# A change to a kernel

A Trainium2 kernel in raw Bass. Each change is traced through the code before it is run; then its result is given, and at the end why.

## The inputs

From the reference program:

~~~python
D_MODEL = 1024
BATCH = 1
SEQ = 512
DEPTH = 1
HEAD_DIM = 64
N_HEADS = D_MODEL // HEAD_DIM
MIX_WIDTH = N_HEADS * HEAD_DIM
N_HEADS_MOBA = N_HEADS // 4
N_HEADS_SB = N_HEADS // 4
N_HEADS_DIL = N_HEADS - N_HEADS_MOBA - N_HEADS_SB
MOBA_BLOCK = 256
MOBA_TOPK = 3
MOBA_QCHUNK = 32
SB_QBLOCK = 128
DIL_CONFIGS = ((128, 1), (512, 4), (2048, 16))
N_GROUPS = 4
EXPERTS_PER_GROUP = 4
MOE_TOPK = 2
D_EXPERT = D_MODEL // 4
NORM_EPS = 1e-6
NEG_INF = -1e30
kernel_name = "hymba_moba_stickbreak_dilated_hmoe"
_drawn_inputs = setup_inputs
def setup_inputs(seed: int = 0) -> dict:
    key = jax.random.key(seed)
    ks = jax.random.split(key, 16)
    f32 = jnp.float32
    D = D_MODEL
    def nrm(k, shape, scale):
        return jax.random.normal(k, shape, f32) * scale
    return {
        "x": nrm(ks[0], (BATCH, SEQ, D), 1.0),
        "ln1_g": 1.0 + nrm(ks[1], (DEPTH, D), 0.02),
        "w_in": nrm(ks[2], (DEPTH, D, 3 * MIX_WIDTH), D ** -0.5),
        "mix_norm_g": 1.0 + nrm(ks[3], (DEPTH, MIX_WIDTH), 0.02),
        "w_out": nrm(ks[4], (DEPTH, MIX_WIDTH, D), MIX_WIDTH ** -0.5),
        "ln2_g": 1.0 + nrm(ks[5], (DEPTH, D), 0.02),
        "w_group_router": nrm(ks[6], (DEPTH, D, N_GROUPS), D ** -0.5),
        "b_group_router": nrm(ks[7], (DEPTH, N_GROUPS), 0.01),
        "w_expert_router": nrm(ks[8], (DEPTH, N_GROUPS, D, EXPERTS_PER_GROUP), D ** -0.5),
        "b_expert_router": nrm(ks[9], (DEPTH, N_GROUPS, EXPERTS_PER_GROUP), 0.01),
        "w_gate": nrm(ks[10], (DEPTH, N_GROUPS, EXPERTS_PER_GROUP, D, D_EXPERT), D ** -0.5),
        "w_up": nrm(ks[11], (DEPTH, N_GROUPS, EXPERTS_PER_GROUP, D, D_EXPERT), D ** -0.5),
        "w_down": nrm(ks[12], (DEPTH, N_GROUPS, EXPERTS_PER_GROUP, D_EXPERT, D), D_EXPERT ** -0.5),
        "final_norm_g": 1.0 + nrm(ks[13], (D,), 0.02),
    }
def setup_inputs(seed=0):
    import zlib
    import numpy as np
    out = dict(_drawn_inputs(seed))
    spreads = {}
    factors = {'mix_norm_g': 3.708,
     'ln2_g': 3.196,
     'b_group_router': 8.0,
     'b_expert_router': 7.798,
     'final_norm_g': 2.746}
    for name, (base, spread) in spreads.items():
        noise = np.random.default_rng([zlib.crc32(name.encode()), seed]).standard_normal(out[name].shape)
        drawn = base * np.exp(spread * noise) if base else spread * noise
        out[name] = __import__('jax').numpy.asarray(drawn.astype(out[name].dtype))
    for name, factor in factors.items():
        out[name] = (out[name] * factor).astype(out[name].dtype)
    return out
~~~

## The kernel

This version passes the check below. Parts that the changes do not touch are left out, as marked.

~~~python
import concourse.bass as bass
from concourse import mybir
from contextlib import ExitStack
P = 128
SEQ, D = 512, 1024
HEADS, HD = 16, 64
TILES = SEQ // P
KC = D // P
PAIRS = HEADS // 2
SOFT_PAIRS = 6
GROUPS, PER_GROUP = 4, 4
EXPERTS = GROUPS * PER_GROUP
DE = D // 4
RC = DE // P
ROUTES = GROUPS + EXPERTS
TOPK = 2
SLOT_TURNS = SEQ // P
EPS = 1e-6
NEG = -1e30
UNITS = 2 * TILES
SETS = 4
EXPERT_TURNS = EXPERTS // SETS
WORDS = KC * 2 * DE + RC * D
COLS = SLOT_TURNS * EXPERTS
BIG = 1 << 20
SLOPES = [2.0 ** (-8.0 * (i + 1) / 4) for i in range(4)] + [2.0 ** (-8.0 * (i + 1) / 8) for i in range(8)]
MIX_GROUPS = [(0, 2), (2, 6), (6, 8)]
class Tally:
    def __init__(self, eng, sem):
        self.eng, self.sem, self.n, self.offset = eng, sem, 0, None
    def now(self):
        return self.n if self.offset is None else self.offset + self.n
    def mark(self, ins):
        ins.then_inc(self.sem, 1)
        self.n += 1
        return self.now()
    def wait(self, value=None):
        self.eng.wait_ge(self.sem, self.now() if value is None else value)
    def step(self, ins):
        self.mark(ins)
        self.wait()
    def enter(self, turn, per):
        self.first, self.per, self.offset = self.n, per, turn * per
    def leave(self, turns):
        assert self.n - self.first == self.per, (self.n - self.first, self.per)
        self.n, self.offset = self.first + turns * self.per, None
def decoder_layer(nc, x, gain1, w_qkv, gain_mix, w_out, gain2, w_route, b_route, w_expert, gain_final, out):
    F32, I32 = mybir.dt.float32, mybir.dt.int32
    U32 = mybir.dt.uint32
    ALU, ACT = mybir.AluOpType, mybir.ActivationFunctionType
    ctx = ExitStack()
    with ctx:
        def sb(name, shape, dt=F32):
            return ctx.enter_context(nc.sbuf_tensor(name, shape, dt))
        def sem(name):
            return ctx.enter_context(nc.semaphore(name))
        x_rows = sb("x_rows", [P, TILES, D])
# ... lines 58 to 60 left out
        wo = mixer_w[:, :].rearrange("p (c n) -> p c n", c=PAIRS)
        attn = sb("attn", [P, WORDS])
        o_all = sb("o_all", [P, PAIRS, SEQ])
        wide = sb("wide", [P, 2 * TILES * SEQ])
        at = [0]
        def part(region, words):
            at[0] += words
            return region[:, at[0] - words:at[0]]
        prob = part(attn, 4 * SEQ).rearrange("p (r n) -> p r n", r=4)
        qT, kT = part(attn, SEQ), part(attn, SEQ)
        v_tok = part(attn, SEQ).rearrange("p (j d) -> p j d", j=TILES)
        bias = part(attn, 2 * SEQ).rearrange("p (a n) -> p a n", a=2)
        log_count = part(attn, 2 * SEQ).rearrange("p (a n) -> p a n", a=2)
        neg_dist = part(attn, SEQ)
        assert at[0] <= WORDS
        probT = wide[:, :].rearrange("p (a j q) -> p a j q", a=2, j=TILES)
        SB_W = [SEQ - P * j for j in range(TILES)]
        SB_AT = [sum(SB_W[:j]) for j in range(TILES)]
        sb_n = sum(SB_W)
        vT = sb("vT", [P, SEQ])
        soft = [wide[:, a * sb_n:(a + 1) * sb_n] for a in range(2)]
        stick = [wide[:, 2 * sb_n:3 * sb_n], attn[:, 0:sb_n]]
        h_rows = o_all[:, :, :].rearrange("p c t -> p (c t)").rearrange("p (t d) -> p t d", t=TILES)
        h2_rows = wide[:, :].rearrange("p (t d) -> p t d", t=TILES)
        ident, ones = sb("ident", [P, P]), sb("ones", [P, P])
        neg_tri, neg_ones, before = sb("neg_tri", [P, P]), sb("neg_ones", [P, P]), sb("before", [P, P])
        slope = sb("slope", [P, 2 * SOFT_PAIRS])
        dist_i = wide[:, 0:SEQ].bitcast(I32)
        mod_i = wide[:, SEQ:2 * SEQ].bitcast(I32)
        hits, count = wide[:, 2 * SEQ:3 * SEQ], wide[:, 3 * SEQ:4 * SEQ]
        gain_m = sb("gain_m", [P, PAIRS])
        wr = sb("wr", [P, KC, ROUTES])
        br = sb("br", [1, ROUTES])
        ss = sb("ss", [P, TILES])
        var, rs, nt = sb("var", [P, TILES]), sb("rs", [P, TILES]), sb("nt", [P, TILES])
# ... lines 96 to 122 left out
        with ExitStack() as projecting:
            def split(name, shape):
                return [projecting.enter_context(nc.sbuf_tensor(f"{name}_{part}", shape, mybir.dt.float32r))
                        for part in ("high", "low")]
            hT = split("hT", [P, KC, SEQ])
            w_even, w_odd = split("w_even", [P, KC, P]), split("w_odd", [P, KC, P])
            w_raw = projecting.enter_context(nc.sbuf_tensor("w_raw", [P, 2, KC, P], F32))
# ... lines 130 to 147 left out
        bank = [ctx.enter_context(nc.psum_tensor(f"bank{i}", [P, 512], F32)) for i in range(8)]
        S, T, O_BANK, PQ, PK, PV = bank[0:2], bank[2:4], bank[4], bank[5], bank[6], bank[7]
        h2_dram = nc.dram_tensor("h2_dram", [SEQ, D], F32).ap()
        y_dram = nc.dram_tensor("y_dram", [SEQ * TOPK, D], F32).ap()
        x_in, gain_in, small_in = [sem(f"x_in{t}") for t in range(TILES)], sem("gain_in"), sem("small_in")
# ... lines 153 to 155 left out
        wo_in, hT_high = sem("wo_in"), sem("hT_high")
# ... lines 157 to 161 left out
        q_done, k_done, v_done = sem("q_done"), sem("k_done"), sem("v_done")
        qk_ready, vT_ready, v_turned, v_ready = sem("qk_ready"), sem("vT_ready"), sem("v_turned"), sem("v_ready")
        score_done, biased, exp_done, normed = sem("score_done"), sem("biased"), sem("exp_done"), sem("normed")
        prob_turned, probT_ready, pv_done, o_ready = sem("prob_turned"), sem("probT_ready"), sem("pv_done"), sem("o_ready")
        z_done, abs_done, ln_done, soft_ready = sem("z_done"), sem("abs_done"), sem("ln_done"), sem("soft_ready")
        stick_sum, stick_exp, stick_ready = sem("stick_sum"), sem("stick_exp"), sem("stick_ready")
        sq_ready, sq_summed, root_ready, y_ready = sem("sq_ready"), sem("sq_summed"), sem("root_ready"), sem("y_ready")
        root_in = sem("root_in")
        mixed, x1_ready, h2_ready, h2_stored = sem("mixed"), sem("x1_ready"), sem("h2_ready"), sem("h2_stored")
        turned2, h2T_ready, routed, logits_ready = sem("turned2"), sem("h2T_ready"), sem("routed"), sem("logits_ready")
# ... lines 172 to 182 left out
        def _(sp):
            for t in range(TILES):
                sp.dma_start(x_rows[:, t, :], x[t * P:(t + 1) * P, :]).then_inc(x_in[t], 16)
            sp.dma_start(gain_row[:, :], gain1.partition_broadcast(P)).then_inc(gain_in, 16)
            def load_w(n, w):
                sp.dma_start(w_whole[w], w_qkv[n, :, w * KC * P:(w + 1) * KC * P]
                             .rearrange("p (c m) -> p c m", c=KC)).then_inc(w_in[w], 16)
# ... lines 190 to 192 left out
            load_w(0, 2)
            sp.dma_start(gain_m[:, :], gain_mix).then_inc(small_in, 16)
            sp.dma_start(wr[:, :, :], w_route.rearrange("p (c n) -> p c n", c=KC)).then_inc(small_in, 16)
            sp.dma_start(br[:, :], b_route).then_inc(small_in, 16)
            sp.dma_start(wo, w_out.rearrange("p (c n) -> p c n", c=PAIRS)).then_inc(wo_in, 16)
            sp.dma_start(sets[0], w_expert[0]).then_inc(expert_in[0], 16)
            sp.wait_ge(rows_ready, TILES)
            sp.dma_start(gain_row[:, :], gain2.partition_broadcast(P)).then_inc(gain_in, 16)
            with sp.Fori(1, PAIRS) as n:
# ... lines 202 to 206 left out
                load_w(n, 2)
            sp.wait_ge(v_done, PAIRS)
            sp.dma_start(sets[1], w_expert[1]).then_inc(expert_in[1], 16)
            sp.wait_ge(mixed, TILES * 2)
            sp.dma_start(sets[2], w_expert[2]).then_inc(expert_in[2], 16)
            sp.dma_start(sets[3], w_expert[3]).then_inc(expert_in[3], 16)
            for t in range(TILES):
# ... lines 214 to 278 left out
            def gather(it, b):
                own.step(pool.tensor_copy(gather_at[:, b:b + 1], slot_of[:, bass.ds(it * SETS + b, 1)]))
                if not isinstance(it, int):
                    pool.tensor_tensor(pool_tick[:, b:b + 1], ones[0:1, 0:1], ones[0:1, 0:1], ALU.add)
                pool.indirect_dma_start(out=x_slot[:, b, :], out_offset=None, in_=h2_dram,
                                        in_offset=bass.IndirectOffsetOnAxis(ap=gather_at[:, b:b + 1].bitcast(U32), axis=0),
                                        bounds_check=last_token, oob_is_err=False).then_inc(gathered[b], 16)
            def scatter(it, b):
                pool.wait_ge(y0_copied, it * SETS + b + 1)
                pool.wait_ge(y1_copied, it * SETS + b + 1)
                own.step(pool.tensor_copy(scatter_at[:, b:b + 1], slot_to[:, bass.ds(it * SETS + b, 1)]))
                pool.tensor_tensor(pool_tick[:, SETS + b:SETS + b + 1], ones[0:1, 0:1], ones[0:1, 0:1], ALU.add)
                pool.indirect_dma_start(out=y_dram, out_offset=bass.IndirectOffsetOnAxis(ap=scatter_at[:, b:b + 1].bitcast(U32), axis=0),
                                        in_=y_slot[:, b, :], in_offset=None,
                                        bounds_check=last_row, oob_is_err=False).then_inc(scattered[b], 16)
# ... lines 294 to 302 left out
        def _(pe):
# ... lines 304 to 311 left out
            def project(n, w, dst, done):
                pe.wait_ge(w_low[w], n + 1)
                terms = ((0, 0), (1, 0), (0, 1))
                for c in range(KC):
                    for k, (of_w, of_h) in enumerate(terms):
                        mm = pe.matmul(dst[:, :], w_split[w][of_w][:, c, :], hT[of_h][:, c, :],
                                       start=(c + k == 0), stop=(c == KC - 1 and k == 2))
                mm.then_inc(done, 1)
            def turn_v(n):
                pe.wait_ge(vT_ready, n + 1)
                for j in range(TILES):
                    mm = pe.transpose(PV[:, j * P:(j + 1) * P], vT[:, j * P:(j + 1) * P], ident[:, :])
                mm.then_inc(v_turned, 1)
# ... lines 325 to 327 left out
            def scores(n, u):
                a, i = divmod(u, TILES)
                w = (i + 1) * P
                if u >= 2:
                    pe.wait_ge(biased, n * UNITS + (u - 1))
                h = slice(a * HD, (a + 1) * HD)
                pe.matmul(S[u % 2][:, 0:w], qT[h, i * P:w], kT[h, 0:w], start=True, stop=True).then_inc(score_done, 1)
            def turn(n, u):
                a, i = divmod(u, TILES)
                pe.wait_ge(normed, n * UNITS + (u + 1))
                if u >= 2:
                    pe.wait_ge(probT_ready, n * UNITS + (u - 1))
                for j in range(i + 1):
                    mm = pe.transpose(T[u % 2][:, j * P:(j + 1) * P], prob[:, u % 4, j * P:(j + 1) * P], ident[:, :])
                mm.then_inc(prob_turned, 1)
            def values(n, a, src, ready):
                ready()
                pe.wait_ge(v_ready, n + 1)
                if a == 0:
                    pe.wait_ge(o_ready, n + 1)
                for j in range(TILES):
                    mm = pe.matmul(O_BANK[a * HD:(a + 1) * HD, j * P:SEQ], v_tok[:, j, a * HD:(a + 1) * HD], src(j),
                                   start=(j == 0), stop=(j == TILES - 1), skip_group_check=True)
                mm.then_inc(pv_done, 1)
            with pe.Fori(0, SOFT_PAIRS) as n:
                pe.wait_ge(qk_ready, 2 * n + 2)
                for u in range(UNITS):
                    scores(n, u)
# ... lines 356 to 361 left out
                    if u == 6:
                        values(n, 0, lambda j: probT[:, 0, j, j * P:SEQ],
                               lambda: pe.wait_ge(probT_ready, n * UNITS + TILES))
                project(n + 1, 0, PQ, q_done)
                turn(n, UNITS - 2)
                project(n + 1, 1, PK, k_done)
                turn(n, UNITS - 1)
                values(n, 1, lambda j: probT[:, 1, j, j * P:SEQ],
                       lambda: pe.wait_ge(probT_ready, n * UNITS + UNITS))
            Z = bank[0:4]
            def stick_z(n, a):
                g = 2 * (n - SOFT_PAIRS) + a
                h = slice(a * HD, (a + 1) * HD)
                for j in reversed(range(TILES)):
                    if g >= 1:
                        pe.wait_ge(stick_exp, (g - 1) * TILES + TILES - j)
                    pe.matmul(Z[j][:, 0:SB_W[j]], kT[h, j * P:(j + 1) * P], qT[h, j * P:SEQ], start=True, stop=False,
                              skip_group_check=True).then_inc(z_done, 1)
            def stick_tail(n, a):
                g = 2 * (n - SOFT_PAIRS) + a
                for j in reversed(range(TILES)):
                    pe.wait_ge(soft_ready, g * TILES + TILES - j)
                    for jj in reversed(range(j, TILES)):
                        mm = pe.matmul(Z[j][:, (jj - j) * P:SB_W[j]], (neg_tri if jj == j else neg_ones)[:, :],
                                       soft[a][:, SB_AT[jj]:SB_AT[jj] + SB_W[jj]], start=False, stop=(jj == j),
                                       skip_group_check=True)
                    mm.then_inc(stick_sum, 1)
            for n in range(SOFT_PAIRS, PAIRS):
                g = 2 * (n - SOFT_PAIRS)
                pe.wait_ge(qk_ready, 2 * n + 2)
                stick_z(n, 0)
                project(n, 2, PV, v_done)
                stick_tail(n, 0)
                turn_v(n)
                stick_z(n, 1)
                if n + 1 < PAIRS:
                    project(n + 1, 0, PQ, q_done)
                    project(n + 1, 1, PK, k_done)
                for a in range(2):
                    if a == 1:
                        stick_tail(n, 1)
                    values(n, a, lambda j, a=a: stick[a][:, SB_AT[j]:SB_AT[j] + SB_W[j]],
                           lambda a=a, g=g: pe.wait_ge(stick_ready, (g + a + 1) * TILES))
            for g, (lo, hi) in enumerate(MIX_GROUPS):
                for n in range(lo, hi):
                    pe.wait_ge(sq_ready, n + 1)
                    mm = pe.matmul(bank[g][:, :], ones[:, :], probT[:, n // TILES, n % TILES, :], start=(n == lo), stop=(n == hi - 1))
                mm.then_inc(sq_summed, 1)
            def turn_h2(t):
                pe.wait_ge(h2_ready, t + 1)
                for c in range(KC):
                    if c % 4 == 0 and t:
                        pe.wait_ge(h2T_ready, 2 * t - 1 + c // 4)
                    mm = pe.transpose(S[c // 4][:, (c % 4) * P:(c % 4 + 1) * P], h2_rows[:, t, c * P:(c + 1) * P], ident[:, :])
                    if c % 4 == 3:
                        mm.then_inc(turned2, 1)
            def route(t):
                o = bank[2][:, t * ROUTES:(t + 1) * ROUTES]
                pe.matmul(o, ones[0:1, :], br[:, :], start=True, stop=False)
                for c in range(KC):
                    if c % 4 == 0:
                        pe.wait_ge(h2T_ready, 2 * t + 1 + c // 4)
                    mm = pe.matmul(o, h2T[:, t % 2, c, :], wr[:, c, :], start=False, stop=(c == KC - 1))
                mm.then_inc(routed, 1)
            pe.wait_ge(wo_in, 16)
            pe.wait_ge(small_in, 48)
            pe.wait_ge(y_ready, PAIRS)
            for t in range(TILES):
                for half in range(2):
                    m = 2 * t + half
                    if m >= 2:
                        pe.wait_ge(x1_ready, m - 1)
                    for n in range(PAIRS):
                        mm = pe.matmul(bank[4 + m % 2][:, :], o_all[:, n, t * P:(t + 1) * P], wo[:, n, half * 512:(half + 1) * 512],
                                       start=(n == 0), stop=(n == PAIRS - 1))
                    mm.then_inc(mixed, 1)
                    if t and half == 0:
                        turn_h2(t - 1)
                if t:
                    route(t - 1)
            turn_h2(TILES - 1)
            route(TILES - 1)
            pe.wait_ge(member_ready, 1)
# ... lines 445 to 458 left out
            XT, GU, AT, Y = bank[0:2], bank[2:4], bank[4], bank[5:7]
            def turn_rows(it, b):
                pe.wait_ge(gathered[b], it * 16 + 16)
                for c in range(KC):
                    if c % 4 == 0 and not (isinstance(it, int) and it + b == 0):
                        pe.wait_ge(xT_ready, it * (2 * SETS) + 2 * b - 1 + c // 4)
                    mm = pe.transpose(XT[c // 4][:, (c % 4) * P:(c % 4 + 1) * P], x_slot[:, b, c * P:(c + 1) * P], ident[:, :])
                mm.then_inc(xT_done, 1)
            def gate_up(it, b, half):
                w = sets[b][:, 0:KC * 2 * DE].rearrange("p (c f) -> p c f", c=KC)
                if half == 0:
                    pe.wait_ge(expert_in[b], it * 16 + 16)
                    if not (isinstance(it, int) and b < 2):
                        pe.wait_ge(act_ready, it * SETS + b - 1)
                pe.wait_ge(xT_ready, it * (2 * SETS) + 2 * b + half + 1)
                for c in range(half * 4, half * 4 + 4):
                    mm = pe.matmul(GU[b % 2][:, :], xT[:, b % 2, c, :], w[:, c, :], start=(c == 0), stop=(c == KC - 1))
                if half:
                    mm.then_inc(gu_done, 1)
            def turn_act(it, b):
                pe.wait_ge(act_ready, it * SETS + b + 1)
                for c in range(RC):
                    mm = pe.transpose(AT[:, c * P:(c + 1) * P], act_t[:, 3, c * P:(c + 1) * P], ident[:, :])
                mm.then_inc(actT_done, 1)
            def down(it, b):
                w = sets[b][:, KC * 2 * DE:].rearrange("p (c d) -> p c d", c=RC)
                pe.wait_ge(actT_ready, it * SETS + b + 1)
                for half in range(2):
                    if not (isinstance(it, int) and it * SETS + b == 0):
                        pe.wait_ge((y0_copied, y1_copied)[half], it * SETS + b)
                    for c in range(RC):
                        mm = pe.matmul(Y[half][:, :], actT[:, b % 2, c, :], w[:, c, half * 512:(half + 1) * 512],
                                       start=(c == 0), stop=(c == RC - 1))
                    mm.then_inc(y_done, 1)
            def expert_step(it, b, first=False):
                before = (it, b - 1) if b else (it - 1, SETS - 1)
                gate_up(it, b, 0)
                if not first:
                    turn_act(*before)
                gate_up(it, b, 1)
                turn_rows(*((it, b + 1) if b + 1 < SETS else (it + 1, 0)))
                if not first:
                    down(*before)
# ... lines 502 to 513 left out
        def _(act):
            own = Tally(act, act_own)
            act.preload_act_table_set("natural_log_exp_and_others")
            def root(v, r, wait, done):
                wait()
                own.step(act.activation(r, v, ACT.Ln))
                act.activation(r, r, ACT.Exp, scale=-0.5).then_inc(done, 1)
            for t in range(TILES):
                act.wait_ge(x_in[t], 16)
                act.activation(h_rows[:, t, :], x_rows[:, t, :], ACT.Square, accum_out=ss[:, t:t + 1]).then_inc(squares_done, 1)
            root(var[:, :], rs[:, :], lambda: act.wait_ge(root_in, 1), root_ready)
            def split_high(n, w):
                act.wait_ge(w_in[w], n * 16 + 16)
                if w == 2:
                    act.wait_ge(q_done, n + 1)
                elif not isinstance(n, int) or n:
                    act.wait_ge((v_done, k_done)[w], n)
                act.activation(w_split[w][0][:, :, :], w_whole[w], ACT.Copy).then_inc(w_high[w], 1)
            split_high(0, 0)
            split_high(0, 1)
            for c in range(KC):
                act.wait_ge(turned, c + 1)
                act.activation(hT[0][:, c, :], S[c % 2][:, :], ACT.Copy).then_inc(hT_high, 1)
            act.wait_ge(count_ready, 1)
            act.activation(log_count[:, 1, :], count, ACT.Ln).then_inc(count_ready, 1)
            def evac_q(n):
                act.wait_ge(q_done, n + 1)
                act.activation(qT, PQ[:, :], ACT.Copy, scale=HD ** -0.5).then_inc(qk_ready, 1)
            def evac_k(n):
                act.wait_ge(k_done, n + 1)
                act.activation(kT, PK[:, :], ACT.Copy).then_inc(qk_ready, 1)
            evac_q(0)
            split_high(0, 2)
            evac_k(0)
            def exponent(n, u):
                a, i = divmod(u, TILES)
                w = (i + 1) * P
                act.wait_ge(biased, n * UNITS + (u + 1))
                act.activation(prob[:, u % 4, 0:w], prob[:, u % 4, 0:w], ACT.Exp, bias=neg_max[:, u:u + 1], scale=-1.0,
                               accum_out=den[:, u:u + 1]).then_inc(exp_done, 1)
            def store_T(n, u):
                a, i = divmod(u, TILES)
                act.wait_ge(prob_turned, n * UNITS + (u + 1))
                act.activation(probT[:, a, 0:i + 1, i * P:(i + 1) * P],
                               T[u % 2][:, 0:(i + 1) * P].rearrange("p (j q) -> p j q", q=P), ACT.Copy).then_inc(probT_ready, 1)
            with act.Fori(0, SOFT_PAIRS) as n:
                for u in range(UNITS):
                    exponent(n, u)
                    if u >= 2:
                        store_T(n, u - 2)
                    if u in (4, 5):
                        split_high(n + 1, u - 4)
                evac_q(n + 1)
                split_high(n + 1, 2)
                store_T(n, UNITS - 2)
                evac_k(n + 1)
                store_T(n, UNITS - 1)
            for n in range(SOFT_PAIRS, PAIRS):
                for a in range(2):
                    g = 2 * (n - SOFT_PAIRS) + a
                    for j in reversed(range(TILES)):
                        cols = stick[a][:, SB_AT[j]:SB_AT[j] + SB_W[j]]
                        act.wait_ge(z_done, g * TILES + TILES - j)
                        if g >= 2:
                            act.wait_ge(pv_done, 2 * SOFT_PAIRS + g - 1)
                        own.step(act.activation(cols, bank[j][:, 0:SB_W[j]], ACT.Abs))
                        own.step(act.activation(cols, cols, ACT.Exp, scale=-1.0))
                        act.activation(cols, cols, ACT.Ln, bias=1.0).then_inc(ln_done, 1)
                    for j in reversed(range(TILES)):
                        cols = stick[a][:, SB_AT[j]:SB_AT[j] + SB_W[j]]
                        act.wait_ge(stick_sum, g * TILES + TILES - j)
                        act.activation(cols, bank[j][:, 0:SB_W[j]], ACT.Exp).then_inc(stick_exp, 1)
                    if a == 0 and n + 1 < PAIRS:
                        split_high(n + 1, 0)
                        split_high(n + 1, 1)
                    if a == 1 and n + 1 < PAIRS:
                        evac_q(n + 1)
                        split_high(n + 1, 2)
                        evac_k(n + 1)
            for n in range(PAIRS):
                act.wait_ge(o_ready, n + 2)
                if n == 0:
                    act.wait_ge(pv_done, 2 * PAIRS)
                act.activation(probT[:, n // TILES, n % TILES, :], o_all[:, n, :], ACT.Square).then_inc(sq_ready, 1)
            for g in range(3):
                root((kT, qT, bias[:, 0, :])[g], prob[:, g, :],
                     lambda g=g: act.wait_ge(root_in, 2 + g), root_ready)
            def evac_h2T(t):
                for half in range(2):
                    act.wait_ge(turned2, 2 * t + half + 1)
                    act.activation(h2T[:, t % 2, 4 * half:4 * half + 4, :],
                                   bank[half][:, :].rearrange("p (c s) -> p c s", c=4), ACT.Copy).then_inc(h2T_ready, 1)
            for t in range(TILES):
                act.wait_ge(x1_ready, 2 * t + 2)
                act.activation(h2_rows[:, t, :], x_rows[:, t, :], ACT.Square, accum_out=ss[:, t:t + 1]).then_inc(squares_done, 1)
                root(var[:, t:t + 1], rs[:, t:t + 1], lambda: act.wait_ge(root_in, 5 + t), root_ready)
                if t:
                    evac_h2T(t - 1)
# ... lines 612 to 621 left out
            def evac_xT(it, b):
                act.wait_ge(xT_done, it * SETS + b + 1)
                for half in range(2):
                    act.activation(xT[:, b % 2, 4 * half:4 * half + 4, :],
                                   bank[half][:, :].rearrange("p (c s) -> p c s", c=4), ACT.Copy).then_inc(xT_ready, 1)
            def silu_exp(it, b):
                act.wait_ge(gu_done, it * SETS + b + 1)
                if not (isinstance(it, int) and it * SETS + b == 0):
                    act.wait_ge(act_ready, it * SETS + b)
                act.activation(act_t[:, 0, :], bank[2 + b % 2][:, 0:DE], ACT.Exp, scale=-1.0).then_inc(sig_ready, 1)
            def evac_actT(it, b):
                act.wait_ge(actT_done, it * SETS + b + 1)
                act.activation(actT[:, b % 2, :, :], bank[4][:, 0:DE].rearrange("p (c s) -> p c s", c=RC),
                               ACT.Copy).then_inc(actT_ready, 1)
            def evac_y0(it, b):
                act.wait_ge(y_done, it * (2 * SETS) + 2 * b + 1)
                if not isinstance(it, int):
                    act.wait_ge(scattered[b], it * 16)
                act.activation(y_slot[:, b, 0:512], bank[5][:, :], ACT.Copy).then_inc(y0_copied, 1)
            def expert_step(it, b, first=False):
                before = (it, b - 1) if b else (it - 1, SETS - 1)
                if not first:
                    evac_actT(*before)
                silu_exp(it, b)
                evac_xT(*((it, b + 1) if b + 1 < SETS else (it + 1, 0)))
                if not first:
                    evac_y0(*before)
# ... lines 649 to 662 left out
        def _(dve):
            own = Tally(dve, dve_own)
            roots = [0]
            def variance(v, total, n):
                dve.tensor_scalar(v, total, 1.0 / n, EPS, ALU.mult, ALU.add).then_inc(root_in, 1)
            def refine(v, r, tmp):
                roots[0] += 1
                dve.wait_ge(root_ready, roots[0])
                own.step(dve.tensor_tensor(tmp, r, r, ALU.mult))
                own.step(dve.tensor_tensor(tmp, tmp, v, ALU.mult))
                own.step(dve.tensor_scalar(tmp, tmp, -0.5, 1.5, ALU.mult, ALU.add))
                own.step(dve.tensor_tensor(r, r, tmp, ALU.mult))
# ... lines 675 to 682 left out
            def split_low(n, w):
                high, low = w_split[w]
                dve.wait_ge(w_high[w], n + 1)
                dve.tensor_tensor(low[:, :, :], w_whole[w], high[:, :, :].bitcast(F32), ALU.subtract).then_inc(w_low[w], 1)
# ... lines 687 to 703 left out
            def evac_vT(n):
                dve.wait_ge(v_done, n + 1)
                dve.tensor_copy(vT[:, :], PV[:, :]).then_inc(vT_ready, 1)
            def evac_v(n):
                dve.wait_ge(v_turned, n + 1)
                dve.tensor_copy(v_tok[:, :, :], PV[:, :].rearrange("p (j d) -> p j d", j=TILES)).then_inc(v_ready, 1)
            def bias_scores(n, u):
                a, i = divmod(u, TILES)
                w = (i + 1) * P
                dve.wait_ge(score_done, n * UNITS + (u + 1))
                dve.memset(dve_tick[:, u:u + 1], 0.0)
                dve.tensor_tensor_reduce(out=prob[:, u % 4, 0:w], in0=S[u % 2][:, 0:w], in1=bias[:, a, SEQ - w:SEQ],
                                         scale=-1.0, scalar=3e38, op0=ALU.add, op1=ALU.min,
                                         accum_out=neg_max[:, u:u + 1]).then_inc(biased, 1)
            def normalise(n, u):
                a, i = divmod(u, TILES)
                w = (i + 1) * P
                dve.wait_ge(exp_done, n * UNITS + (u + 1))
                own.step(dve.reciprocal(rden[:, u:u + 1], den[:, u:u + 1]))
                dve.tensor_scalar(prob[:, u % 4, 0:w], prob[:, u % 4, 0:w], rden[:, u:u + 1], None, ALU.mult).then_inc(normed, 1)
            def evac_o(n):
                dve.wait_ge(pv_done, 2 * n + 2)
                if isinstance(n, int):
                    dst = o_all[:, n, :]
                else:
                    dst = o_all[:, bass.ds(n, 1), :].rearrange("p a t -> p (a t)")
                dve.tensor_copy(dst, O_BANK[:, :]).then_inc(o_ready, 1)
            with dve.Fori(0, SOFT_PAIRS) as n:
                own.enter(n, 2 + UNITS)
# ... lines 733 to 749 left out
                split_low(n + 1, 2)
                evac_o(n)
            own.leave(SOFT_PAIRS)
            for n in range(SOFT_PAIRS, PAIRS):
                for a in range(2):
                    g = 2 * (n - SOFT_PAIRS) + a
                    for j in reversed(range(TILES)):
# ... lines 757 to 760 left out
                        diag = soft[a][:, SB_AT[j]:SB_AT[j] + P]
                        dve.tensor_tensor(diag, diag, before[:, :], ALU.mult).then_inc(soft_ready, 1)
                    if a == 0:
                        evac_vT(n)
                        evac_v(n)
                        if n + 1 < PAIRS:
                            split_low(n + 1, 0)
                            split_low(n + 1, 1)
                if n + 1 < PAIRS:
                    split_low(n + 1, 2)
                evac_o(n)
            dve.wait_ge(small_in, 48)
            for g, (lo, hi) in enumerate(MIX_GROUPS):
                v = (kT, qT, bias[:, 0, :])[g]
                dve.wait_ge(sq_summed, g + 1)
                variance(v, bank[g][:, :], (hi - lo) * P)
                dve.wait_ge(root_in, 2 + g)
                refine(v, prob[:, g, :], bias[:, 1, :])
                for n in range(lo, hi):
                    dve.scalar_tensor_tensor(out=o_all[:, n, :], in0=o_all[:, n, :], scalar=gain_m[:, n:n + 1],
                                             in1=prob[:, g, :], op0=ALU.mult, op1=ALU.mult).then_inc(y_ready, 1)
            for t in range(TILES):
                for half in range(2):
                    cols = x_rows[:, t, half * 512:(half + 1) * 512]
                    dve.wait_ge(mixed, 2 * t + half + 1)
                    dve.tensor_tensor(cols, bank[4 + half][:, :], cols, ALU.add).then_inc(x1_ready, 1)
                dve.wait_ge(squares_done, TILES + t + 1)
                variance(var[:, t:t + 1], ss[:, t:t + 1], D)
                dve.wait_ge(root_in, 5 + t)
                refine(var[:, t:t + 1], rs[:, t:t + 1], nt[:, t:t + 1])
                dve.wait_ge(gain_in, 32)
                dve.scalar_tensor_tensor(out=h2_rows[:, t, :], in0=x_rows[:, t, :], scalar=rs[:, t:t + 1], in1=gain_row[:, :],
                                         op0=ALU.mult, op1=ALU.mult).then_inc(h2_ready, 1)
            def best(lo):
                for t in range(lo, lo + TILES):
                    own.mark(dve.max(out=top[:, t, :], in_=pad[:, t, :]))
                own.wait()
                for t in range(lo, lo + TILES):
                    own.mark(dve.max_index(out=top_i[:, t, :], in_max=top[:, t, :], in_values=pad[:, t, :]))
                own.wait()
                own.step(dve.tensor_copy(idx_f[:, lo:lo + TILES, :], top_i[:, lo:lo + TILES, 0:2]))
# ... lines 802 to 806 left out
            best(0)
            dve.tensor_scalar(gsm[:, 0, :], top[:, 0:TILES, 0], -1.0, None, ALU.mult).then_inc(gate_in, 1)
            own.step(dve.tensor_tensor(pick[:, :, :], iota[:, 0:GROUPS].unsqueeze(1).to_broadcast([P, TILES, GROUPS]),
                                       idx_f[:, 0:TILES, 0:1].to_broadcast([P, TILES, GROUPS]), ALU.is_equal))
# ... lines 811 to 869 left out
            def swiglu(it, b):
                gu = bank[2 + b % 2]
                dve.wait_ge(sig_ready, it * SETS + b + 1)
                own.step(dve.tensor_scalar(act_t[:, 1, :], act_t[:, 0, :], 1.0, None, ALU.add))
                own.step(dve.reciprocal(act_t[:, 1, :], act_t[:, 1, :]))
                own.step(dve.tensor_tensor(act_t[:, 2, :], gu[:, 0:DE], act_t[:, 1, :], ALU.mult))
                dve.tensor_tensor(act_t[:, 3, :], gu[:, DE:2 * DE], act_t[:, 2, :], ALU.mult).then_inc(act_ready, 1)
            def evac_y1(it, b):
                dve.wait_ge(y_done, it * (2 * SETS) + 2 * b + 2)
                if not isinstance(it, int):
                    dve.wait_ge(scattered[b], it * 16)
                dve.tensor_copy(y_slot[:, b, 512:1024], bank[6][:, :]).then_inc(y1_copied, 1)
            def expert_step(it, b, first=False):
                swiglu(it, b)
                if not first:
                    evac_y1(*((it, b - 1) if b else (it - 1, SETS - 1)))
# ... lines 886 to 910 left out
def kernel(x, ln1_g, w_in, mix_norm_g, w_out, ln2_g, w_group_router, b_group_router, w_expert_router,
# ... lines 912 to 936 left out
    args = [nc.dram_tensor(n, a.shape, mybir.dt.float32, kind="ExternalInput").ap() for n, a in arrays.items()]
    out = nc.dram_tensor("out", (SEQ, D), mybir.dt.float32, kind="ExternalOutput").ap()
# ... lines 939 to 942 left out
~~~

## The check

Each version is built for the chip and then run in the instruction-level simulator with its race detector on. The run must end, and the outputs must be finite and agree with the reference within bounds. A version can fail by a data race, a semaphore race, a deadlock, NaN or inf, wrong values, a read of memory that it has not written, or a refusal by the build. The simulator fills memory that was never written with NaN and refuses most reads of bytes that still belong to an earlier tile.

## Change 1, to the kernel above

~~~diff
--- before.py
+++ after.py
@@ -25,6 +25,9 @@
 BIG = 1 << 20
 SLOPES = [2.0 ** (-8.0 * (i + 1) / 4) for i in range(4)] + [2.0 ** (-8.0 * (i + 1) / 8) for i in range(8)]
 MIX_GROUPS = [(0, 2), (2, 6), (6, 8)]
+MIX_STEPS = [(g, t, half) for g in range(3) for t in range(TILES) for half in range(2)]
+MIX_BANKS = [5 + m % 2 if m < 4 * TILES else 3 + m % 4 for m in range(6 * TILES)]
+FILLS = [0, 3, 8, 11, 4 * TILES]
 class Tally:
     def __init__(self, eng, sem):
         self.eng, self.sem, self.n, self.offset = eng, sem, 0, None
@@ -78,6 +81,7 @@
         SB_AT = [sum(SB_W[:j]) for j in range(TILES)]
         sb_n = sum(SB_W)
         vT = sb("vT", [P, SEQ])
+        squares = [bias[:, 0, :], bias[:, 1, :], log_count[:, 0, :], log_count[:, 1, :]]
         soft = [wide[:, a * sb_n:(a + 1) * sb_n] for a in range(2)]
         stick = [wide[:, 2 * sb_n:3 * sb_n], attn[:, 0:sb_n]]
         h_rows = o_all[:, :, :].rearrange("p c t -> p (c t)").rearrange("p (t d) -> p t d", t=TILES)
@@ -89,6 +93,7 @@
         mod_i = wide[:, SEQ:2 * SEQ].bitcast(I32)
         hits, count = wide[:, 2 * SEQ:3 * SEQ], wide[:, 3 * SEQ:4 * SEQ]
         gain_m = sb("gain_m", [P, PAIRS])
+        mix_var, mix_root, mix_tmp = (sb(n, [P, 3 * TILES]) for n in ("mix_var", "mix_root", "mix_tmp"))
         wr = sb("wr", [P, KC, ROUTES])
         br = sb("br", [1, ROUTES])
         ss = sb("ss", [P, TILES])
@@ -165,7 +170,7 @@
         prob_turned, probT_ready, pv_done, o_ready = sem("prob_turned"), sem("probT_ready"), sem("pv_done"), sem("o_ready")
         z_done, abs_done, ln_done, soft_ready = sem("z_done"), sem("abs_done"), sem("ln_done"), sem("soft_ready")
         stick_sum, stick_exp, stick_ready = sem("stick_sum"), sem("stick_exp"), sem("stick_ready")
-        sq_ready, sq_summed, root_ready, y_ready = sem("sq_ready"), sem("sq_summed"), sem("root_ready"), sem("y_ready")
+        sq_ready, sq_summed, root_ready, wo_scaled = sem("sq_ready"), sem("sq_summed"), sem("root_ready"), sem("wo_scaled")
         root_in = sem("root_in")
         mixed, x1_ready, h2_ready, h2_stored = sem("mixed"), sem("x1_ready"), sem("h2_ready"), sem("h2_stored")
         turned2, h2T_ready, routed, logits_ready = sem("turned2"), sem("h2T_ready"), sem("routed"), sem("logits_ready")
@@ -207,7 +212,7 @@
                 load_w(n, 2)
             sp.wait_ge(v_done, PAIRS)
             sp.dma_start(sets[1], w_expert[1]).then_inc(expert_in[1], 16)
-            sp.wait_ge(mixed, TILES * 2)
+            sp.wait_ge(mixed, len(MIX_STEPS))
             sp.dma_start(sets[2], w_expert[2]).then_inc(expert_in[2], 16)
             sp.dma_start(sets[3], w_expert[3]).then_inc(expert_in[3], 16)
             for t in range(TILES):
@@ -386,27 +391,64 @@
                                        soft[a][:, SB_AT[jj]:SB_AT[jj] + SB_W[jj]], start=False, stop=(jj == j),
                                        skip_group_check=True)
                     mm.then_inc(stick_sum, 1)
-            for n in range(SOFT_PAIRS, PAIRS):
-                g = 2 * (n - SOFT_PAIRS)
-                pe.wait_ge(qk_ready, 2 * n + 2)
-                stick_z(n, 0)
-                project(n, 2, PV, v_done)
-                stick_tail(n, 0)
-                turn_v(n)
-                stick_z(n, 1)
-                if n + 1 < PAIRS:
-                    project(n + 1, 0, PQ, q_done)
-                    project(n + 1, 1, PK, k_done)
-                for a in range(2):
-                    if a == 1:
-                        stick_tail(n, 1)
-                    values(n, a, lambda j, a=a: stick[a][:, SB_AT[j]:SB_AT[j] + SB_W[j]],
-                           lambda a=a, g=g: pe.wait_ge(stick_ready, (g + a + 1) * TILES))
-            for g, (lo, hi) in enumerate(MIX_GROUPS):
+            def sum_squares(lo, hi):
                 for n in range(lo, hi):
+                    g = [n < high for _, high in MIX_GROUPS].index(True)
                     pe.wait_ge(sq_ready, n + 1)
-                    mm = pe.matmul(bank[g][:, :], ones[:, :], probT[:, n // TILES, n % TILES, :], start=(n == lo), stop=(n == hi - 1))
-                mm.then_inc(sq_summed, 1)
+                    for t in range(TILES):
+                        mm = pe.matmul(PV[:, g * TILES + t:g * TILES + t + 1], squares[n % 4][:, t * P:(t + 1) * P], ones[:, 0:1],
+                                       start=(n == MIX_GROUPS[g][0]), stop=(n + 1 == MIX_GROUPS[g][1]), skip_group_check=True)
+                    mm.then_inc(sq_summed, 1)
+            def mix(first, end):
+                for m in range(first, end):
+                    g, t, half = MIX_STEPS[m]
+                    bank_users = [i for i in range(m) if MIX_BANKS[i] == MIX_BANKS[m]]
+                    if bank_users:
+                        pe.wait_ge(x1_ready, bank_users[-1] + 1)
+                    elif MIX_BANKS[m] == 4:
+                        pe.wait_ge(o_ready, PAIRS + 1)
+                    lo, hi = MIX_GROUPS[g]
+                    if t + half == 0:
+                        pe.wait_ge(wo_scaled, hi)
+                        pe.wait_ge(o_ready, hi + 1)
+                    for n in range(lo, hi):
+                        mm = pe.matmul(bank[MIX_BANKS[m]][:, :], o_all[:, n, t * P:(t + 1) * P], wo[:, n, half * 512:(half + 1) * 512],
+                                       start=(n == lo), stop=(n == hi - 1))
+                    mm.then_inc(mixed, 1)
+            def stick_values(n, a):
+                values(n, a, lambda j: stick[a][:, SB_AT[j]:SB_AT[j] + SB_W[j]],
+                       lambda: pe.wait_ge(stick_ready, (2 * (n - SOFT_PAIRS) + a + 1) * TILES))
+            n = SOFT_PAIRS
+            pe.wait_ge(qk_ready, 2 * n + 2)
+            stick_z(n, 0)
+            project(n, 2, PV, v_done)
+            stick_tail(n, 0)
+            turn_v(n)
+            stick_z(n, 1)
+            project(n + 1, 0, PQ, q_done)
+            pe.wait_ge(v_ready, n + 1)
+            sum_squares(0, SOFT_PAIRS)
+            project(n + 1, 1, PK, k_done)
+            stick_values(n, 0)
+            stick_tail(n, 1)
+            stick_values(n, 1)
+            n += 1
+            pe.wait_ge(qk_ready, 2 * n + 2)
+            stick_z(n, 0)
+            pe.wait_ge(root_in, 3)
+            project(n, 2, PV, v_done)
+            mix(FILLS[0], FILLS[1])
+            stick_tail(n, 0)
+            turn_v(n)
+            stick_z(n, 1)
+            mix(FILLS[1], FILLS[2])
+            stick_values(n, 0)
+            stick_tail(n, 1)
+            mix(FILLS[2], FILLS[3])
+            stick_values(n, 1)
+            mix(FILLS[3], FILLS[4])
+            pe.wait_ge(v_ready, PAIRS)
+            sum_squares(SOFT_PAIRS, PAIRS)
             def turn_h2(t):
                 pe.wait_ge(h2_ready, t + 1)
                 for c in range(KC):
@@ -423,21 +465,12 @@
                         pe.wait_ge(h2T_ready, 2 * t + 1 + c // 4)
                     mm = pe.matmul(o, h2T[:, t % 2, c, :], wr[:, c, :], start=False, stop=(c == KC - 1))
                 mm.then_inc(routed, 1)
-            pe.wait_ge(wo_in, 16)
             pe.wait_ge(small_in, 48)
-            pe.wait_ge(y_ready, PAIRS)
-            for t in range(TILES):
-                for half in range(2):
-                    m = 2 * t + half
-                    if m >= 2:
-                        pe.wait_ge(x1_ready, m - 1)
-                    for n in range(PAIRS):
-                        mm = pe.matmul(bank[4 + m % 2][:, :], o_all[:, n, t * P:(t + 1) * P], wo[:, n, half * 512:(half + 1) * 512],
-                                       start=(n == 0), stop=(n == PAIRS - 1))
-                    mm.then_inc(mixed, 1)
-                    if t and half == 0:
-                        turn_h2(t - 1)
+            first = FILLS[-1]
+            for t in range(TILES):
+                mix(first + 2 * t, first + 2 * t + 2)
                 if t:
+                    turn_h2(t - 1)
                     route(t - 1)
             turn_h2(TILES - 1)
             route(TILES - 1)
@@ -545,6 +578,12 @@
             evac_q(0)
             split_high(0, 2)
             evac_k(0)
+            def scale_wo(n):
+                if isinstance(n, int):
+                    rows = wo[:, n, :]
+                else:
+                    rows = wo[:, bass.ds(n, 1), :].rearrange("p a d -> p (a d)")
+                act.activation(rows, rows, ACT.Copy, scale=gain_m[:, bass.ds(n, 1)]).then_inc(wo_scaled, 1)
             def exponent(n, u):
                 a, i = divmod(u, TILES)
                 w = (i + 1) * P
@@ -563,11 +602,20 @@
                         store_T(n, u - 2)
                     if u in (4, 5):
                         split_high(n + 1, u - 4)
+                    if u == 6:
+                        act.wait_ge(wo_in, 16)
+                        act.wait_ge(small_in, 48)
+                        scale_wo(n)
                 evac_q(n + 1)
                 split_high(n + 1, 2)
                 store_T(n, UNITS - 2)
                 evac_k(n + 1)
                 store_T(n, UNITS - 1)
+            def square(n):
+                act.wait_ge(o_ready, n + 2)
+                if n >= 4:
+                    act.wait_ge(sq_summed, n - 3)
+                act.activation(squares[n % 4], o_all[:, n, :], ACT.Square).then_inc(sq_ready, 1)
             for n in range(SOFT_PAIRS, PAIRS):
                 for a in range(2):
                     g = 2 * (n - SOFT_PAIRS) + a
@@ -583,28 +631,31 @@
                         cols = stick[a][:, SB_AT[j]:SB_AT[j] + SB_W[j]]
                         act.wait_ge(stick_sum, g * TILES + TILES - j)
                         act.activation(cols, bank[j][:, 0:SB_W[j]], ACT.Exp).then_inc(stick_exp, 1)
-                    if a == 0 and n + 1 < PAIRS:
+                    if a == 0 and n == SOFT_PAIRS:
                         split_high(n + 1, 0)
                         split_high(n + 1, 1)
-                    if a == 1 and n + 1 < PAIRS:
+                        for k in range(4):
+                            square(k)
+                        scale_wo(SOFT_PAIRS)
+                        scale_wo(SOFT_PAIRS + 1)
+                    if a == 0 and n > SOFT_PAIRS:
+                        square(SOFT_PAIRS)
+                    if a == 1 and n == SOFT_PAIRS:
                         evac_q(n + 1)
                         split_high(n + 1, 2)
                         evac_k(n + 1)
-            for n in range(PAIRS):
-                act.wait_ge(o_ready, n + 2)
-                if n == 0:
-                    act.wait_ge(pv_done, 2 * PAIRS)
-                act.activation(probT[:, n // TILES, n % TILES, :], o_all[:, n, :], ACT.Square).then_inc(sq_ready, 1)
-            for g in range(3):
-                root((kT, qT, bias[:, 0, :])[g], prob[:, g, :],
-                     lambda g=g: act.wait_ge(root_in, 2 + g), root_ready)
+                        for k in range(4, SOFT_PAIRS):
+                            square(k)
+                        root(mix_var[:, 0:2 * TILES], mix_root[:, 0:2 * TILES], lambda: act.wait_ge(root_in, 3), root_ready)
+            square(PAIRS - 1)
+            root(mix_var[:, 2 * TILES:], mix_root[:, 2 * TILES:], lambda: act.wait_ge(root_in, 4), root_ready)
             def evac_h2T(t):
                 for half in range(2):
                     act.wait_ge(turned2, 2 * t + half + 1)
                     act.activation(h2T[:, t % 2, 4 * half:4 * half + 4, :],
                                    bank[half][:, :].rearrange("p (c s) -> p c s", c=4), ACT.Copy).then_inc(h2T_ready, 1)
             for t in range(TILES):
-                act.wait_ge(x1_ready, 2 * t + 2)
+                act.wait_ge(x1_ready, FILLS[-1] + 2 * t + 2)
                 act.activation(h2_rows[:, t, :], x_rows[:, t, :], ACT.Square, accum_out=ss[:, t:t + 1]).then_inc(squares_done, 1)
                 root(var[:, t:t + 1], rs[:, t:t + 1], lambda: act.wait_ge(root_in, 5 + t), root_ready)
                 if t:
@@ -750,6 +801,15 @@
                 split_low(n + 1, 2)
                 evac_o(n)
             own.leave(SOFT_PAIRS)
+            def add_mixed(first, end):
+                for m in range(first, end):
+                    g, t, half = MIX_STEPS[m]
+                    cols = x_rows[:, t, half * 512:(half + 1) * 512]
+                    dve.wait_ge(mixed, m + 1)
+                    if m >= 2 * TILES:
+                        dve.wait_ge(x1_ready, m + 1 - 2 * TILES)
+                    dve.scalar_tensor_tensor(out=cols, in0=bank[MIX_BANKS[m]][:, :], scalar=mix_root[:, g * TILES + t:g * TILES + t + 1],
+                                             in1=cols, op0=ALU.mult, op1=ALU.add).then_inc(x1_ready, 1)
             for n in range(SOFT_PAIRS, PAIRS):
                 for a in range(2):
                     g = 2 * (n - SOFT_PAIRS) + a
@@ -762,28 +822,32 @@
                         dve.tensor_tensor(diag, diag, before[:, :], ALU.mult).then_inc(soft_ready, 1)
                     if a == 0:
                         evac_vT(n)
-                        evac_v(n)
                         if n + 1 < PAIRS:
+                            evac_v(n)
                             split_low(n + 1, 0)
                             split_low(n + 1, 1)
-                if n + 1 < PAIRS:
+                        else:
+                            add_mixed(FILLS[0], FILLS[1])
+                            evac_v(n)
+                if n == SOFT_PAIRS:
                     split_low(n + 1, 2)
-                evac_o(n)
-            dve.wait_ge(small_in, 48)
-            for g, (lo, hi) in enumerate(MIX_GROUPS):
-                v = (kT, qT, bias[:, 0, :])[g]
-                dve.wait_ge(sq_summed, g + 1)
-                variance(v, bank[g][:, :], (hi - lo) * P)
-                dve.wait_ge(root_in, 2 + g)
-                refine(v, prob[:, g, :], bias[:, 1, :])
-                for n in range(lo, hi):
-                    dve.scalar_tensor_tensor(out=o_all[:, n, :], in0=o_all[:, n, :], scalar=gain_m[:, n:n + 1],
-                                             in1=prob[:, g, :], op0=ALU.mult, op1=ALU.mult).then_inc(y_ready, 1)
-            for t in range(TILES):
-                for half in range(2):
-                    cols = x_rows[:, t, half * 512:(half + 1) * 512]
-                    dve.wait_ge(mixed, 2 * t + half + 1)
-                    dve.tensor_tensor(cols, bank[4 + half][:, :], cols, ALU.add).then_inc(x1_ready, 1)
+                    dve.wait_ge(sq_summed, SOFT_PAIRS)
+                    for g, (lo, hi) in enumerate(MIX_GROUPS[0:2]):
+                        cols = slice(g * TILES, (g + 1) * TILES)
+                        variance(mix_var[:, cols], PV[:, cols], (hi - lo) * P)
+                    dve.wait_ge(root_in, 3)
+                    refine(mix_var[:, 0:2 * TILES], mix_root[:, 0:2 * TILES], mix_tmp[:, 0:2 * TILES])
+                    evac_o(n)
+            add_mixed(FILLS[1], FILLS[3])
+            evac_o(PAIRS - 1)
+            add_mixed(FILLS[3], FILLS[4])
+            dve.wait_ge(sq_summed, PAIRS)
+            cols = slice(2 * TILES, 3 * TILES)
+            variance(mix_var[:, cols], PV[:, cols], (PAIRS - SOFT_PAIRS) * P)
+            dve.wait_ge(root_in, 4)
+            refine(mix_var[:, cols], mix_root[:, cols], mix_tmp[:, cols])
+            for t in range(TILES):
+                add_mixed(FILLS[-1] + 2 * t, FILLS[-1] + 2 * t + 2)
                 dve.wait_ge(squares_done, TILES + t + 1)
                 variance(var[:, t:t + 1], ss[:, t:t + 1], D)
                 dve.wait_ge(root_in, 5 + t)
~~~

### Trace

1. The hunks in order.
 - Constants `MIX_STEPS` (24 triples), `MIX_BANKS` (banks 5, 6 for m<16, then 3..6) and `FILLS` = [0, 3, 8, 11, 16].
 - `squares`: four 512-word views over `bias` and `log_count` in `attn`.
 - `mix_var`, `mix_root`, `mix_tmp`: three [128, 12] F32 tiles.
 - Semaphore `y_ready` is replaced by `wo_scaled`.
 - SP waits `mixed` at 24 instead of 8 before sets 2 and 3.
 - PE: the stick loop is unrolled for pairs 6 and 7. `sum_squares` writes columns of PV (bank 7), and `mix` writes banks 3..6. The old `sq_ready` loop and the old mixing loop go, with their waits on `wo_in` and `y_ready`.
 - ACT: adds `scale_wo` (in place on `wo`) and `square`, moves `root` for the groups, and changes the `x1_ready` count.
 - DVE: adds `add_mixed`, the group variances from PV and a reordered `evac_o`. The old normalising block goes.

2. Where do `squares` lie? `attn` holds prob 0:2048, qT to 2560, kT to 3072, v_tok to 3584, bias 3584:4608, log_count 4608:5632. `stick[1]` is `attn[:, 0:1280]`, so it does not meet them. The last reader of `bias` is `bias_scores(5, 7)`. ACT waits `biased` up to 48 in `exponent(5, 7)` before any `square`, so the first four overwrites come after that reader. The builder of `bias` from `log_count` is left out; `own.enter(n, 2 + UNITS)` suggests two counted steps for it, but the lines cannot be checked.

3. Is `wo` complete before `scale_wo`? At u == 6 ACT runs `act.wait_ge(wo_in, 16)` and `act.wait_ge(small_in, 48)`. Three DMAs of 16 make 48, so both `wo` and `gain_m` have fully landed. `rows` is one pair's 1024 columns, and the scale is a [128, 1] pointer, which ScalarE takes as a per-partition operand. PE later waits `wo_scaled` at `hi`, which also replaces its removed `wo_in` wait. Closed.

4. PV in the first stick pair. PE issues `turn_v(6)`, `stick_z(6, 1)`, `project(7, 0, PQ, q_done)`, then `pe.wait_ge(v_ready, n + 1)` at 7. The DVE copy `evac_v(6)` has finished reading bank 7 by then, so no collision with the `sum_squares` columns arises there.

5. Can `sum_squares(0, SOFT_PAIRS)` run to its end? It loops n = 0..5, each with `pe.wait_ge(sq_ready, n + 1)`, so it needs `sq_ready` values 1..6. The printed lines increment that semaphore only in `square`, on ACT.

6. ACT order for n = 6, a = 0. The Abs/Exp/Ln loop waits `z_done` 1..4. The Exp loop waits `stick_sum` 1..4, given by `stick_tail(6, 0)`, which PE has already issued. Then come `split_high(7, 0)` and `split_high(7, 1)`: the first waits `v_done` 7, from `project(6, 2, PV, v_done)`, and the second waits `k_done` 7, from the soft loop's last projection. Then `for k in range(4): square(k)` runs; `o_ready` is needed at 2..5 and is supplied by `evac_o` of pairs 0..3. `sq_ready` reaches 4. Then `scale_wo(6)` and `scale_wo(7)`. Nothing stalls here.

7. PE meanwhile. At n = 0..3 the waits at 1..4 pass. At n = 4 PE waits `sq_ready` at 5, which only `square(4)` gives.

8. Where is `square(4)`? In `for k in range(4, SOFT_PAIRS): square(k)`, under `if a == 1 and n == SOFT_PAIRS:`, after `evac_k(n + 1)`. So ACT must first finish the a = 1 pass. With g = 1 its first loop waits `z_done` 5..8: `stick_z(6, 1)` precedes `sum_squares` on PE, and its own waits are on `stick_exp` 1..4 from step 6. That passes, and DVE can produce `soft_ready` for a = 1.

9. The second loop of that pass runs `act.wait_ge(stick_sum, g * TILES + TILES - j)`. For j = 3 that is 4 + 4 − 3 = 5. Increments 5..8 come from `stick_tail(n, 1)` with n = 6. On PE that call stands after `sum_squares(0, SOFT_PAIRS)`, `project(n + 1, 1, PK, k_done)` and `stick_values(n, 0)`.

10. Does anything break this ring? PE is held at `sq_ready` ≥ 5 and cannot reach `stick_tail(6, 1)`. ACT is held at `stick_sum` ≥ 5 and cannot reach `square(4)`. Each stream meets its own waits in program order; the Trainium skill describes an independent instruction stream per engine, synchronised only by semaphores, and TensorE matmuls start in program order. The left-out PE and ACT lines nearby show no place for these increments: the unrolled section is printed whole.

11. A second ring has the same shape. ACT's `evac_k(7)` waits `k_done` 8, from `project(7, 1, PK, k_done)`, also after `sum_squares(0, 6)` on PE, while `square(4)` stands after `evac_k(7)`. So the placement is blocked twice, on every schedule.

12. Is there an earlier stall or race before this point? `square(4)` would also wait `sq_summed` at 1, which n = 0 in PE gives; that one is harmless. DVE waits `sq_summed` at 6 before `evac_o(6)` and becomes a third victim. SP waits `v_done` 8, downstream of the same stall. The soft loop gains only `scale_wo`, whose waits are on DMAs issued at the start.

13. Another fault on the same code: in `sum_squares`, `start=(n == MIX_GROUPS[g][0])` holds for all four t. The Trainium skill's PSUM page says `first_mm` clears the written bits of the whole 2 KiB bank over the quadrants. At n = 0, t = 1 clears column 0's bit, and so on, leaving only column 3 set. At n = 1 columns 0..2 are overwritten instead of added. The variance of group 0 would lose pair 0 for three token tiles, and groups 1 and 2 would lose their first pair likewise. These are wrong finite sums, but no output is reached with them.

14. `mix` in passing: m = 0 uses bank 5 after `wait_ge(qk_ready, 16)`, so `evac_q(7)` and `evac_k(7)` have read PQ and PK. `pe.wait_ge(root_in, 3)` puts `project(7, 2, PV)` behind both variance reads, the earlier `root_in` of 1 counted. SBUF growth is 144 bytes per partition, or three padded tiles, which is small.

15. Weighing. The accumulate-bit fault of step 13 gives wrong values, but only if the run finishes. The ring of steps 7 to 10 is certain and comes first: PE waits for `sq_ready` 5, ACT for `stick_sum` 5, each behind the other. No build refusal or race is visible ahead of it. The forecast is a deadlock during pair 6.

Verdict before the run: it deadlocks (chance of passing: 2 in 100).

### Result

The version deadlocked.

~~~text
DeadlockException: Deadlock detected!
simulate(): machine quiescent with 60 timeline(s) still parked — deadlock:
  core 0 I-1705: parked on SemWait { wait: SyncWait { sync_type: semaphore, id: 154, ant_name: Some("stick_sum"), wait_mode: sem_ge_imm, wait_value: Some(5), wait_reg: None }, receive_overhead_ns: 8 }
  core 0 I-2293: parked on SemWait { wait: SyncWait { sync_type: semaphore, id: 111, ant_name: Some("wv_high"), wait_mode: sem_ge_imm, wait_value: Some(8), wait_reg: None }, receive_overhead_ns: 7 }
  core 0 I-239: parked on SemWait { wait: SyncWait { sync_type: semaphore, id: 155, ant_name: Some("stick_exp"), wait_mode: sem_ge_imm, wait_value: Some(5), wait_reg: None }, receive_overhead_ns: 35 }
[cut]
~~~

## Trying a fix

Steps 7 to 11 found this ring. ACT is parked at `stick_sum` 5 and the copy of `wv_high` 8 is downstream; PE's `sq_ready` 5 is not in the cut message. `square(4)` and `square(5)` belong before the a = 1 pass. Step 13's shared-bank `start` slip is mended too.

~~~diff
--- before.py
+++ after.py
@@ -398,5 +398,5 @@
                     for t in range(TILES):
                         mm = pe.matmul(PV[:, g * TILES + t:g * TILES + t + 1], squares[n % 4][:, t * P:(t + 1) * P], ones[:, 0:1],
-                                       start=(n == MIX_GROUPS[g][0]), stop=(n + 1 == MIX_GROUPS[g][1]), skip_group_check=True)
+                                       start=(n == lo and t == 0), stop=(n + 1 == MIX_GROUPS[g][1]), skip_group_check=True)
                     mm.then_inc(sq_summed, 1)
             def mix(first, end):
@@ -635,5 +635,5 @@
                         split_high(n + 1, 0)
                         split_high(n + 1, 1)
-                        for k in range(4):
+                        for k in range(SOFT_PAIRS):
                             square(k)
                         scale_wo(SOFT_PAIRS)
@@ -645,6 +645,4 @@
                         split_high(n + 1, 2)
                         evac_k(n + 1)
-                        for k in range(4, SOFT_PAIRS):
-                            square(k)
                         root(mix_var[:, 0:2 * TILES], mix_root[:, 0:2 * TILES], lambda: act.wait_ge(root_in, 3), root_ready)
             square(PAIRS - 1)
~~~

All six squares now precede ACT's a = 1 waits. `square(4)` and `square(5)` wait `sq_summed` 1 and 2, which PE reaches from squares 0 and 1, with `project(7, 0)` fed by the earlier `split_high`. One `start` per call clears bank 7 once, so every column overwrites first and then adds. The counts of `root_in` and `x1_ready` recount well through pair 7. Left-out waits and rounding of the reordered sums are the remaining risk. Chance of passing: 85 in 100.

The patched version passed the check.

The pass confirms that with all six squares ahead of the a = 1 pass the ring is gone; the patched version was not run on a chip. It cures the fault. It changes ACT's order: ACT now waits `sq_summed` 1 and 2 for squares 4 and 5 before `scale_wo` and the a = 1 pass, where the change had those squares after that pass. The `start` edit mends step 13's slip, but no run tested it alone. That `wv_high` is `w_high[2]` rests on left-out lines.

## Why change 1 failed

The rule is in the code and on the Trainium skill's architecture page: one in-order stream per engine, ordered against the others only by semaphores, so a wait must not stand ahead of what its own supplier needs. A chip would hang too; not run. Before the change, every square and its sum came after the stick loop on both engines.

For step 13, the rule is on the skill's PSUM page: a starting matmul clears the written bits of its whole bank over the quadrants it writes. The earlier kernel gave each group its own bank and one start. The `start=(n == lo and t == 0)` form issues one start per call; the other columns find clear bits, overwrite first and then add.

The trace in hindsight. Steps 7 to 9 decided it, and their counts hold on recounting. Step 12 is false in one point: "DVE waits `sq_summed` at 6 before `evac_o(6)` and becomes a third victim". DVE stops earlier, at `split_low(n + 1, 2)`, which likely waits on the listed `wv_high`. The code order alone shows it.

Step 13's second fault is real by the skill's PSUM page, though the failing run reached no output with it and the patched version mended it at the same time. Step 2's reading of `own.enter` was a guess, and the `soft_ready` and `stick_ready` supplies rested on left-out lines; the parked `stick_sum` wait settles that the a = 0 pass completed.

To carry over. When work is interleaved into an unrolled multi-engine loop, run each consuming wait against the producer's position in the other engine's program order, for the first count that the earlier branch does not supply. Where several columns share a PSUM bank, also check which matmul carries the start flag.
